# A change to a kernel

A Trainium2 kernel in raw Bass. Each change is traced through the code before it is run; then its result is given, and at the end why.

## The inputs

From the reference program:

~~~python
D_MODEL = 1024
BATCH = 1
SEQ = 512
DEPTH = 2
GRID_W = 64
CTX_LEN = 256
N_MIXERS = 2
N_FNET_LAYERS = (DEPTH + 1) // 2
N_RWKV_LAYERS = DEPTH // 2
N_VRES_LAYERS = N_RWKV_LAYERS - 1
FNET_GROUPS = 4
FNET_GROUP_DIM = D_MODEL // FNET_GROUPS
HEAD_SIZE = 64
N_HEADS = D_MODEL // HEAD_SIZE
D_DECAY_LORA = 64
D_AAA_LORA = 64
D_MV_LORA = 32
D_GATE_LORA = 128
N_DIRS = 2
N_EXPERTS = 16
D_EXPERT = 1024
CAPACITY_FACTOR = 2
NORM_EPS = 1e-6
LNX_EPS = 64e-5
CHUNK = 128
D_MIX = D_MODEL
GMLP_HEADS = 4
GMLP_HEAD_DIM = 64
GMLP_W = GMLP_HEADS * GMLP_HEAD_DIM
SSD_HEADS = 6
SSD_HEAD_DIM = 64
SSD_W = SSD_HEADS * SSD_HEAD_DIM
SSD_GROUPS = 2
SSD_STATE = 64
SSD_CONV = 4
SSD_XBC = SSD_W + 2 * SSD_GROUPS * SSD_STATE
MLA_HEADS = 6
MLA_NOPE = 64
MLA_ROPE = 32
MLA_V = 64
MLA_W = MLA_HEADS * MLA_V
MLA_Q_RANK = 384
MLA_KV_RANK = 256
ROPE_BASE = 10000.0
D_FF = 4 * D_MODEL
EPS = 1e-6
IN_WIDTHS = (2 * GMLP_W, SSD_W, SSD_XBC, SSD_HEADS, MLA_Q_RANK, MLA_KV_RANK, MLA_ROPE)
def setup_inputs(seed=0):
    out = dict(first_inputs(seed))
    for name, value in second_inputs(seed + 1).items():
        if name != "x":
            out[name + "_2"] = value
    return out
def setup_inputs(seed=0):
    import zlib
    import numpy as np
    out = dict(_drawn_inputs(seed))
    spreads = {}
    factors = {'ada_b': 3.055,
     'fnet_bo': 8.0,
     'rw_w1': 3.51,
     'rw_w2': 3.481,
     'rw_lnx_b': 8.0,
     'gmlp_v_norm_g_2': 8.0,
     'gmlp_b_s_2': 8.0,
     'ssd_conv_b_2': 2.832,
     'ssd_norm_g_2': 4.084,
     'mla_q_norm_g_2': 8.0,
     'mla_kv_norm_g_2': 8.0,
     'final_norm_g_2': 2.816}
    for name, (base, spread) in spreads.items():
        noise = np.random.default_rng([zlib.crc32(name.encode()), seed]).standard_normal(out[name].shape)
        drawn = base * np.exp(spread * noise) if base else spread * noise
        out[name] = __import__('jax').numpy.asarray(drawn.astype(out[name].dtype))
    for name, factor in factors.items():
        out[name] = (out[name] * factor).astype(out[name].dtype)
    return out
~~~

## The kernel

This version passes the check below. Parts that the changes do not touch are left out, as marked.

~~~python
import math
from contextlib import ExitStack
import numpy as np
import concourse.bass as bass
from concourse import mybir
F32 = mybir.dt.float32
F32R = mybir.dt.float32r
ALU = mybir.AluOpType
ACT = mybir.ActivationFunctionType
AX = mybir.AxisListType.X
P = 128
D = 1024
KT = D // P
TX, TC = 512, 256
TA = TX + TC
# ... lines 16 to 32 left out
    off, at = 0, {}
# ... lines 34 to 38 left out
        at[name] = off
# ... lines 40 to 44 left out
def weight_plan(a):
# ... lines 46 to 53 left out
    def ada(first, last):
# ... lines 55 to 110 left out
        for half in range(2):
# ... lines 112 to 126 left out
def build(nc, a, out, table):
    marks = {}
    ctx = ExitStack()
    with ctx:
        def sb(name, shape):
            return ctx.enter_context(nc.sbuf_tensor(name, shape, F32))
        def semaphore(name):
            return ctx.enter_context(nc.semaphore(name))
        def both(name, shape):
            with nc.sbuf_tensor(name, shape, F32) as plain:
                pass
            return plain, ctx.enter_context(nc.sbuf_tensor(name + "_rounded", shape, F32R))
        X, X_r = both("X", [P, KT, TA])
        H, H_r = both("H", [P, KT, TA])
        ring, ring_r = both("ring", [P, NSLOT, SLOT])
        vec = sb("vec", [P, NVEC])
        ident = sb("ident", [P, P])
        ones = sb("ones", [P, P])
        bones = sb("bones", [P, P])
        id64 = sb("id64", [P, 64])
        iota = sb("iota", [P, 64])
# ... lines 148 to 160 stand in the diff
            t = of[:, off:off + n]
            if len(dims) == 2:
                return t.rearrange("p (a b) -> p a b", b=dims[1])
            if len(dims) == 3:
                return t.rearrange("p (a b c) -> p a b c", b=dims[1], c=dims[2])
            if len(dims) == 4:
                return t.rearrange("p (a b c d) -> p a b c d", b=dims[1], c=dims[2], d=dims[3])
            return t
        sems = {
            "T": semaphore("tensor_done"), "V": semaphore("vector_done"),
            "A": semaphore("scalar_done"), "G": semaphore("pool_done"),
            "const": semaphore("constants_loaded"), "out": semaphore("output_stored"),
        }
        for i in range(NSLOT):
            sems[f"slot{i}"] = semaphore(f"weight_slot_{i}_loaded")
        for i in range(5):
            sems[f"st{i}"] = semaphore(f"stage_tile_{i}_stored_by_pool")
            sems[f"sa{i}"] = semaphore(f"stage_tile_{i}_stored_by_scalar")
        for i in range(8):
            sems[f"dk{i}"] = semaphore(f"decay_tile_{i}_stored")
        for i in range(4):
            sems[f"sg{i}"] = semaphore(f"gate_tile_{i}_stored")
        sems["wkvc"] = semaphore("scan_constants_loaded")
        for i in range(2, 7):
            sems[f"x{i}"] = semaphore(f"early_expert_weight_{i}_loaded")
        for i in range(2):
            sems[f"ld{i}"] = semaphore(f"chunk_buffer_{i}_loaded")
            for n in range(2):
                sems[f"lv{i}{n}"] = semaphore(f"values_{i}_{n}_loaded")
                sems[f"lf{i + 2 * n}"] = semaphore(f"first_values_{i + 2 * n}_loaded")
# ... lines 191 to 196 stand in the diff
        inputs_in, constants_in, output_out = sems["const"], sems["aux"], sems["out"]
        count = dict.fromkeys(sems, 0)
        waited = {}
        def did(e, ins, name=None, by=1):
            count[e] += by
            if name is not None:
                assert name not in marks, name
                marks[name] = (e, count[e])
        def at(step):
            e, v = table.get(step, ("T", 1)) if not table else table[step]
            return sems[e], v
        def later(eng, step):
            e, v = table.get(step, ("T", 1)) if not table else table[step]
            fresh = waited.get((eng.engine, e), 0) < v
            if fresh:
                waited[eng.engine, e] = v
            return fresh
        def own(eng, e):
            waited[eng.engine, e] = count[e]
            return sems[e], count[e]
# ... lines 217 to 229 left out
        def bank(pe, key):
            while nbank[0] % 8 in pinned:
                nbank[0] += 1
            b = nbank[0] % 8
            nbank[0] += 1
            if owner[b] is not None:
                if later(pe, "free." + owner[b]):
                    pe.wait_ge(*at("free." + owner[b]))
            owner[b] = key
            marks["bank." + key] = ("bank", b)
            return ps[:, b, :]
        def tile(eng, key):
            if later(eng, key):
                eng.wait_ge(*at(key))
            return ps[:, table["bank." + key][1] if table else 0, :]
# ... lines 245 to 249 left out
        place, before, taken = {}, {}, [(-1, None)] * NSLOT
# ... lines 251 to 271 left out
        def split_low(eng, name, e="V", done=vector_done):
# ... lines 273 to 276 left out
            did(e, eng.tensor_tensor(ring_r[:, s, 0:n], ring[:, s, 0:n], ring_r[:, place[name + ".hi"][0], 0:n].bitcast(F32),
                                     ALU.subtract).then_inc(done, 1), "ws." + name)
# ... lines 279 to 283 left out
        def weight(pe, name, of=ring):
# ... lines 285 to 295 left out
        def wkv_first_loads(sp):
# ... lines 297 to 300 left out
            did("wkvc", sp.dma_start(RST, a["rst"]).then_inc(sems["wkvc"], 16), by=16)
            did("wkvc", sp.dma_start(MD[:, :, :], a["md"].rearrange("p (d c) -> p d c", d=2)).then_inc(sems["wkvc"], 16), by=16)
            did("wkvc", sp.dma_start(LM[:, :, :], a["lm"].rearrange("p (d c) -> p d c", d=2)).then_inc(sems["wkvc"], 16), "wkvc", by=16)
# ... lines 304 to 309 left out
            for u, d, c, img, first in steps[0]:
                for n, s, h in chunk_streams(d, False):
                    did(f"ld{d}", sp.dma_start(LD[h, d, n, :].rearrange("p (k t) -> p k t", t=CH),
                                               dram[s][h, :, c * CH:c * CH + CH]).then_inc(sems[f"ld{d}"], 16), by=16)
# ... lines 314 to 321 left out
            for m in range(KT):
                if later(sp, f"go.{m}"):
                    sp.wait_ge(*at(f"go.{m}"))
                did(f"sg{m % 4}", sp.dma_start(*stored("g", m, m % 4, TX)).then_inc(sems[f"sg{m % 4}"], 16), f"s.g.{m}", by=16)
            for u, d, c, img, first in steps[1]:
                value_loads(sp, u, d, c)
        def wkv_loads(sp):
# ... lines 329 to 336 left out
            for n in range(1, len(steps)):
                for u, d, c, img, first in steps[n]:
                    if later(sp, f"til{u - 2}"):
                        sp.wait_ge(*at(f"til{u - 2}"))
                    for i, s, h in chunk_streams(d, img):
                        did(f"ld{d}", sp.dma_start(LD[h, d, i, :].rearrange("p (k t) -> p k t", t=CH),
                                                   dram[s][h, :, c * CH:c * CH + CH]).then_inc(sems[f"ld{d}"], 16), by=16)
# ... lines 344 to 348 left out
        def value_loads(eng, u, d, c):
            sem = f"lv{d}{u // 2 % 2}" if u >= 4 else f"lf{u}"
            for q in range(2):
                did(sem, eng.dma_start(SV[u // 2 % 2][d][q][rows(q), :, :],
                                       values_dram[c * CH:c * CH + CH, :].rearrange("t (j q f) -> t q j f", q=2, f=CH)[:, q]).then_inc(sems[sem], 16), by=16)
            marks[f"lv{u}"] = (sem, count[sem])
        V, A_, T_, G_ = "V", "A", "T", "G"
# ... lines 356 to 405 left out
        def root_scalar(act, tag, segs):
# ... lines 407 to 411 left out
            for s0, sn in segs if tag not in ADA_OF else ():
                t = tile(act, f"{tag}.ss{s0}")
                did(A_, act.activation(rs[:, s0:s0 + sn], t[:, 0:sn], ACT.Abs_reciprocal_sqrt, bias=eps[:, 0:1], scale=1.0 / D).then_inc(scalar_done, 1), f"free.{tag}.ss{s0}")
        def shift_scalar(act, tag, segs, behind=None):
# ... lines 416 to 418 left out
            for k in range(KT):
                if later(act, f"{tag}.g{k}"):
                    act.wait_ge(*at(f"{tag}.g{k}"))
                for i, (s0, sn) in enumerate(segs):
                    did(A_, act.activation(H[:, k, s0:s0 + sn], H[:, k, s0:s0 + sn], ACT.Identity,
                                           bias=ada[:, layer, 24 * n + k, i:i + 1]).then_inc(scalar_done, 1))
# ... lines 425 to 446 left out
        def low_vector(dve, norm, m):
# ... lines 448 to 450 left out
            did(V, dve.tensor_tensor(H_r[:, m, 0:TX], H[:, m, 0:TX], high_tile(norm, m).bitcast(F32), ALU.subtract).then_inc(vector_done, 1), f"{t0}hl{m}")
# ... lines 452 to 462 left out
        def mean_vector(dve, norm, to, tmp=None):
# ... lines 464 to 574 left out
        def gain_vector(dve, layer, n):
# ... lines 576 to 579 left out
            did(V, dve.scalar_tensor_tensor(gsc[:, layer, n, :, :], sc, 1.0,
                                            g.unsqueeze(2).to_broadcast([P, KT, 2]), ALU.add, ALU.mult).then_inc(vector_done, 1))
# ... lines 582 to 682 left out
        def fnet_scalar(act):
            if later(act, "fz"):
                act.wait_ge(*at("fz"))
            for tt in range(6):
                for gg in range(2):
                    if gg:
                        t = tile(act, f"f1.{tt}.{gg}").rearrange("p (g c) -> p g c", c=256)
                        for lo, hi in ((0, P), (P + 1, 2 * P)):
                            did(A_, act.activation(Z[:, tt, 2:4, lo:hi], t[:, :, lo:hi], ACT.Copy).then_inc(scalar_done, 1))
# ... lines 692 to 713 left out
        def fnet_vector(dve):
# ... lines 715 to 717 left out
            for tt in range(6):
                t = tile(dve, f"f1.{tt}.0").rearrange("p (g c) -> p g c", c=256)
                for lo, hi in ((0, P), (P + 1, 2 * P)):
                    did(V, dve.tensor_copy(Z[:, tt, 0:2, lo:hi], t[:, :, lo:hi]).then_inc(vector_done, 1))
# ... lines 722 to 737 left out
            did(V, dve.tensor_tensor(fb, ada[:, 0, 16:24, :], bo, ALU.mult).then_inc(vector_done, 1))
# ... lines 739 to 744 left out
        HT = S(0, 6, D)
# ... lines 746 to 795 left out
        def rest_low(dve, m, n):
            x0, x1, c0, c1 = parts_of(m)[n]
            o = slice(m * P, m * P + P)
            if later(dve, f"rh.{m}.{n}"):
                dve.wait_ge(*at(f"rh.{m}.{n}"))
            did(V, dve.tensor_tensor(YSX_r[:, x0:x1, o], YSX[:, x0:x1, o], RHX[m % 3][:, x0:x1, :].bitcast(F32), ALU.subtract).then_inc(vector_done, 1))
            did(V, dve.tensor_tensor(YSC_r[:, c0:c1, o], YSC[:, c0:c1, o], RHC[m % 3][:, c0:c1, :].bitcast(F32), ALU.subtract).then_inc(vector_done, 1), f"rl.{m}.{n}")
        def gated_low(dve, j):
            if later(dve, f"yh.{j}"):
                dve.wait_ge(*at(f"yh.{j}"))
            did(V, dve.scalar_tensor_tensor(quarters(YSX_r[:, j, :]), quarters(YSX[:, j, :]), GC[:, j:j + 1], YHI(j).bitcast(F32),
                                            ALU.mult, ALU.subtract).then_inc(vector_done, 1), f"yl.{j}")
        HDC = S(18432, 256)
# ... lines 809 to 815 stand in the diff
        AT = scr[0:NE, 20736:20736 + TA]
        AFF = S(21504, 6, NE)
        POST = S(21600, 6, NE)
# ... lines 819 to 822 left out
        RANK = scr[0:NE, 19200 + TA:19200 + 2 * TA]
        POSM = scr[32:32 + NE, 20736:20736 + TA]
        SMX = S(0, 8, TX)
        SMX_r = S(0, 8, TX, of=scr_r)
        SMC_r = S(4096, 4, TC, of=scr_r)
        AB = S(5120, 2, 512)
        sel = S(19200, 12, P)
        def XS(q):
            return H[:, :, :].rearrange("p k t -> p (k t)")[:, 3072 * q:3072 * q + 3072].rearrange(
                "p (k e c) -> p k e c", k=KT, c=96)
# ... lines 833 to 889 left out
        def router_vector(dve, i):
# ... lines 891 to 894 left out
                t = tile(dve, f"z{i}.{s0}")
                did(V, dve.scalar_tensor_tensor(LZ[:, s0:s0 + sn], t[0:NE, 0:sn], FACTOR, small_rs[0:NE, s0:s0 + sn],
                                                ALU.mult, ALU.mult).then_inc(vector_done, 1), f"free.z{i}.{s0}")
# ... lines 898 to 904 stand in the diff
                for half in range(2):
                    ks = range(4 * half, 4 * half + 4)
                    def image():
                        for k in ks:
                            if nm != "d":
                                if later(pe, f"free.xs{i}.{e // 4}.{k}"):
                                    pe.wait_ge(*at(f"free.xs{i}.{e // 4}.{k}"))
                            for n in range(2):
                                w = weight(pe, f"w{nm}{i}.{e}.{half}.{n}")
                                ins = pe.matmul(bx[64 * n:64 * n + 64, :], stat_x(k), w[:, k % 4, :], start=k == 0, stop=k == KT - 1)
                        return ins
                    def context():
                        for k in ks:
                            if nm != "d":
                                if later(pe, f"free.xs{i}.{e // 4}.{k}"):
                                    pe.wait_ge(*at(f"free.xs{i}.{e // 4}.{k}"))
                            for n in range(4):
                                w = weight(pe, f"w{nm}{i}.{e}.{half}.{n // 2}")
# ... lines 923 to 944 left out
            def turn(e):
# ... lines 946 to 948 left out
                for f in range(4):
                    ins = pe.transpose(b[:, f * P:f * P + P], HDX[:, f * P:f * P + P], ident[:, :])
                did(T_, ins.then_inc(tensor_done, 1), f"hx{i}.{e}")
                if i == 0:
                    b = bank(pe, f"hc{i}.{e}")
                    for f in range(2):
                        ins = pe.transpose(b[:, f * P:f * P + P], HDC[:, f * P:f * P + P], ident[:, :])
# ... lines 956 to 961 left out
            for e in range(NE):
                xs = XS((e // 4) % 2)
                def first(nm, between=None):
                    product(nm, e, lambda k: xs[:, k, e % 4, 0:64], lambda k: xs[:, k, e % 4, 64:96], between)
                first("g", (lambda: turn(e - 1)) if e else None)
# ... lines 967 to 974 stand in the diff
            second(NE - 1)
        def experts_scalar(act, i, spread):
            def turned(e):
# ... lines 978 to 999 left out
            for e in range(NE):
# ... lines 1001 to 1009 left out
                if e >= 12:
                    spread(e - 12)
# ... lines 1012 to 1018 left out
                rest_high(act, 0, 0)
            out(NE - 1)
# ... lines 1021 to 1030 stand in the diff
                did(V, dve.tensor_tensor(HDX, t, HDX, ALU.mult).then_inc(vector_done, 1), f"free.ux{i}.{e}")
                if i == 0:
                    t = tile(dve, f"uc{i}.{e}")
                    if later(dve, f"free.gc{i}.{e}"):
# ... lines 1035 to 1042 stand in the diff
                    gated_low(dve, j)
                for j in {12: (0, 1, 2), 13: (3, 4, 5), 15: (6, 8, 9, 10)}.get(e, ()) if i == 0 else ():
                    gated(dve, j)
# ... lines 1046 to 1049 left out
        def moe_tensor(pe, i):
            segs = moe_segs(i)
            ntt = 6 if i == 0 else 4
            for tt in range(ntt):
                if tt == 2:
                    if later(pe, f"aff{i}"):
                        pe.wait_ge(*at(f"aff{i}"))
                    for n, (s0, sn) in enumerate(segs):
# ... lines 1058 to 1061 left out
                for half in range(2):
# ... lines 1063 to 1065 left out
                    did(T_, ins.then_inc(tensor_done, 1), f"ht{i}.{tt}.{half}")
# ... lines 1067 to 1072 left out
            for tt in range(ntt):
                ins = pe.transpose(b[:, tt * NE:tt * NE + NE], POSM[:, tt * P:tt * P + P],
                                   ident[32:32 + NE, 32:32 + NE])
            did(T_, ins.then_inc(tensor_done, 1), f"pt{i}")
            def gather(q):
# ... lines 1078 to 1083 left out
                    pe.wait_ge(*at(f"htl{i}"))
                for k in range(KT):
                    b = bank(pe, f"xs{i}.{q}.{k}")
# ... lines 1087 to 1096 stand in the diff
                for n, pre, j in spread_items(i, part):
                    w, s0 = (TX, 0) if pre == "" else (TC, TX)
# ... lines 1099 to 1105 stand in the diff
                    if later(pe, f"yl.{j}"):
                        pe.wait_ge(*at(f"yl.{j}"))
                    pe.matmul(b, YSX_r[:, j, m * P:m * P + P], SMX_r[:, j, :], start=j == 0, stop=False)
# ... lines 1109 to 1113 left out
            for m in range(KT):
                bx, bc = bank(pe, f"mo0.{m}.0"), bank(pe, f"mo0.{m}.{TX}")
                o = slice(m * P, m * P + P)
                for n, (x0, x1, c0, c1) in enumerate(parts_of(m)):
# ... lines 1118 to 1128 left out
        def moe_scalar(act, i):
# ... lines 1130 to 1133 left out
            for tt in range(ntt):
# ... lines 1135 to 1137 left out
                        did(A_, act.activation(AT[:, s0:s0 + sn], t[0:NE, 0:sn], ACT.Copy).then_inc(scalar_done, 1), f"free.at{i}.{s0}")
                for half in range(2):
                    t = tile(act, f"ht{i}.{tt}.{half}")
# ... lines 1141 to 1146 stand in the diff
                    ada_scalar(act, b, b == ADA_TOPK[1] - 1)
                    if n < ntt:
                        rounded(n)
# ... lines 1150 to 1152 left out
            def spread(part):
# ... lines 1154 to 1160 left out
            experts_scalar(act, i, spread)
# ... lines 1162 to 1171 left out
        def moe_vector(dve, i):
# ... lines 1173 to 1178 left out
            did(V, dve.tensor_tensor(AFF[:, 0:ntt, :], t, MX[:, 0:ntt].unsqueeze(2).to_broadcast([P, ntt, NE]),
                                     ALU.subtract).then_inc(vector_done, 1), f"lg{i}")
# ... lines 1181 to 1187 left out
            did(V, dve.tensor_tensor(AFF[:, 0:ntt, :], AFF[:, 0:ntt, :],
                                     MX[:, 0:ntt].unsqueeze(2).to_broadcast([P, ntt, NE]), ALU.mult).then_inc(vector_done, 1), f"aff{i}")
# ... lines 1190 to 1201 left out
            for s0, sn in segs:
                did(V, dve.tensor_tensor_scan(RANK[:, s0:s0 + sn], ones[0:NE, 0:1].to_broadcast([NE, sn]),
# ... lines 1204 to 1207 left out
            did(V, dve.tensor_scalar(POSM[:, 0:w], RANK[:, 0:w], -1.0, None, ALU.add).then_inc(vector_done, 1), f"posm{i}")
            t = tile(dve, f"pt{i}")
            did(V, dve.tensor_copy(POST[:, 0:ntt, :], t[:, 0:ntt * NE].rearrange("p (t e) -> p t e", e=NE)).then_inc(vector_done, 1), f"free.pt{i}")
# ... lines 1211 to 1218 stand in the diff
                        GM_r[:, tt, 0:4 * c].rearrange("p (e c) -> p e c", c=c),
                        iota[:, 0:c].unsqueeze(1).to_broadcast([P, 4, c]),
                        POST[:, tt, 4 * q:4 * q + 4].unsqueeze(2).to_broadcast([P, 4, c]), ALU.is_equal).then_inc(vector_done, 1))
                marks[f"gm{i}.{q}"] = (V, count[V])
            def take(q):
                xs = XS(q % 2)
                if q >= 2:
                    if later(dve, f"ux{i}.{4 * (q - 2) + 3}"):
                        dve.wait_ge(*at(f"ux{i}.{4 * (q - 2) + 3}"))
# ... lines 1228 to 1230 left out
                for k in range(KT):
                    t = tile(dve, f"xs{i}.{q}.{k}")
                    did(V, dve.tensor_scalar(xs[:, k, :, 0:64], t[:, 0:256].rearrange("p (e c) -> p e c", c=64), ada[:, i, 24 + k, 0:1], None, ALU.add).then_inc(vector_done, 1), None if i == 0 else f"free.xs{i}.{q}.{k}")
                    if i == 0:
# ... lines 1235 to 1240 stand in the diff
                    t = tile(dve, f"pb{i}.{pre}{j}")
                    if later(dve, f"free.ab{i}.{pre}{j}"):
                        dve.wait_ge(*at(f"free.ab{i}.{pre}{j}"))
                    ab = AB[:, n % 2, 0:sn]
# ... lines 1245 to 1251 stand in the diff
            rest_low(dve, 0, 0)
            gated(dve, 7)
            gated(dve, 11)
# ... lines 1255 to 1260 left out
                    rest_low(dve, m + 3, 0)
        def moe_pool(pool, i):
# ... lines 1263 to 1272 stand in the diff
        XJ = S(6144, KT, TA)
        ST = [S(12288 + TA * n, TA) for n in range(10)]
        LH = S(12288 + 10 * TA, 2, TA)
        SQ, RN, AS0, AS1 = ST[5], ST[6], ST[8], ST[9]
        KS = [ST[7], S(12288 + 12 * TA, TA)]
# ... lines 1278 to 1283 left out
        def rw_tensor(pe):
            def xj(j):
                return lambda k, s0, sn: XJ[:, k, s0:s0 + sn]
            def down(tag, wn, j, last_name, of=XJ, between=None):
# ... lines 1288 to 1372 left out
        def shifted(eng, e, done, k):
            def sub(out_, a_, b_):
                did(e, eng.tensor_tensor(out_, a_, b_, ALU.subtract).then_inc(done, 1))
# ... lines 1376 to 1379 left out
            h, to = H[:, k, :], XX[:, k, :]
# ... lines 1381 to 1401 left out
        def rw_vector(dve):
# ... lines 1403 to 1415 left out
            def mix(n, tiles=range(KT)):
                j = order[n]
                to = XX if j == 5 else XJ
# ... lines 1419 to 1433 left out
            for m in range(KT):
# ... lines 1435 to 1438 left out
                if later(dve, f"ks.{m}"):
                    dve.wait_ge(*at(f"ks.{m}"))
# ... lines 1441 to 1448 left out
                for d, AS in ((0, AS0), (1, AS1)):
                    did(V, dve.tensor_scalar(ST[3 + d], AS, col("ka", m), small[:, 32 + m:33 + m], ALU.mult, ALU.add).then_inc(vector_done, 1))
# ... lines 1451 to 1480 left out
        def rw_scalar(act):
            def store_keys(m):
                if later(act, f"kout.{m}"):
                    act.wait_ge(*at(f"kout.{m}"))
                for s, stream in enumerate(("kk", "kka0", "kka1", "kd0", "kd1")):
                    did(f"sa{s}", act.dma_start(*stored(stream, m, s, TA)).then_inc(sems[f"sa{s}"], 16), f"s.{stream}.{m}", by=16)
# ... lines 1487 to 1664 left out
        def chunk_streams(d, img):
            lo, hi, every = slice(0, 64), slice(64, 128), slice(0, 128)
# ... lines 1667 to 1717 left out
        def chunk_scan(dve, u, d, c, img, first):
# ... lines 1719 to 1722 left out
            read = u - 1 if u < 3 else u - 2
# ... lines 1724 to 2207 left out
        def post_tensor(pe):
# ... lines 2209 to 2218 left out
            spread = kept("va.0")
# ... lines 2220 to 2803 left out
        def mix_vector(dve, l):
# ... lines 2805 to 2860 left out
            did(V, dve.tensor_tensor(DEC[:, 0, :].rearrange("p (c h) -> p c h", h=6), ends, a2, ALU.subtract).then_inc(vector_done, 1))
            did(V, dve.tensor_copy(DEC[:, 1, :].rearrange("p (c h) -> p c h", h=6), ends).then_inc(vector_done, 1), f"{t0}dc")
            for h in range(6):
                for c in range(4):
                    did(V, dve.tensor_scalar(WW[:, h, c * P:c * P + P], ABS[:, h, c * P:c * P + P],
                                             AC2[:, 0, 6 * c + h:6 * c + h + 1], 0.0, ALU.subtract, ALU.min).then_inc(vector_done, 1))
                marks[f"{t0}sg_{h}"] = (V, count[V])
            for g in range(2):
                t = tile(dve, f"{t0}cb{g}")
                did(V, dve.tensor_tensor(CB[:, g, :].rearrange("p (c t) -> p c t", t=P), t.rearrange("p (c t) -> p c t", t=P),
                                         CAU2.unsqueeze(1).to_broadcast([P, 4, P]), ALU.mult).then_inc(vector_done, 1), f"free.{t0}cb{g}")
# ... lines 2872 to 2877 left out
            for c in range(4):
                did(V, dve.tensor_tensor(XW[:, 6 * c:6 * c + 6, :], TOK[:, c, 0:384].rearrange("p (h c) -> p h c", c=64),
                                         DEC[:, 0, 6 * c:6 * c + 6].unsqueeze(2).to_broadcast([P, 6, 64]), ALU.mult).then_inc(vector_done, 1))
# ... lines 2881 to 2893 left out
            for m in range(2):
                t = tile(dve, f"{t0}gm{m}").rearrange("p (c t) -> p c t", t=P)
                mm = MIX[:, m, :].rearrange("p (c t) -> p c t", t=P)
                did(V, dve.tensor_tensor(mm, t, GB[:, m, :].unsqueeze(1).to_broadcast([P, 4, P]), ALU.add).then_inc(vector_done, 1), f"free.{t0}gm{m}")
# ... lines 2898 to 2926 left out
            for m in range(3):
                ta = tile(dve, f"{t0}ya{m}")
                to = tile(dve, f"{t0}yo{m}")
                y = MIX[:, 2 + m, :]
                for q in range(2):
                    if later(dve, f"{t0}ea{2 * m + q}"):
                        dve.wait_ge(*at(f"{t0}ea{2 * m + q}"))
                    did(V, dve.tensor_tensor(MIX[rows(q), 2 + m, :], to[rows(q), :], ABS[rows(q), 2 * m + q, :], ALU.mult).then_inc(vector_done, 1))
# ... lines 2935 to 2995 left out
        def low_weights(dve, l, j):
# ... lines 2997 to 3000 left out
            did(V, dve.tensor_tensor(ring_r[:, at_slot, :], ring[:, at_slot, :], WHI[j % 2].bitcast(F32), ALU.subtract).then_inc(vector_done, 1), f"ws.{name}")
        def mlp_tensor(pe, l):
            t0 = f"i{l}."
            for j, (half, kind, i, n, name) in enumerate(mlp_slots(l)):
# ... lines 3005 to 3023 left out
                else:
                    if i == 0:
                        banks = [bank(pe, f"{t0}m2{half}.{4 * n + m}.0") for m in range(4)]
                    for m in range(4):
                        o = slice(m * P, m * P + P)
                        for k in range(4):
                            f = 4 * i + k
                            if later(pe, f"{t0}hb{16 * half + f}"):
                                pe.wait_ge(*at(f"{t0}hb{16 * half + f}"))
# ... lines 3033 to 3037 left out
                        if i == 3:
                            did(T_, ins.then_inc(tensor_done, 1), f"{t0}m2{half}.{4 * n + m}.0")
# ... lines 3040 to 3066 left out
        def mlp_vector(dve, l):
# ... lines 3068 to 3072 left out
            for j, (half, kind, i, n, name) in enumerate(slots):
                if kind == 1:
# ... lines 3075 to 3078 left out
                    for f in (16 * half + 2 * i, 16 * half + 2 * i + 1):
                        if later(dve, f"{t0}hbh{f}"):
                            dve.wait_ge(*at(f"{t0}hbh{f}"))
                        did(V, dve.tensor_tensor(low_tile(f % 16), halves(RL[:, f % 2, :]),
                                                 halves(HBH[:, f % 16, :].bitcast(F32)), ALU.subtract).then_inc(vector_done, 1), f"{t0}hb{f}")
# ... lines 3084 to 3099 left out
        def _(sp):
            def load(dst, src, name):
                did("const", sp.dma_start(dst, src).then_inc(inputs_in, 16), by=16)
            load(vec[:, :], a["vecs"], "c")
            load(ident[:, :], a["ident"], "c")
# ... lines 3105 to 3110 stand in the diff
            for name, src in plan:
                if STOP is not None and not table.get("wf." + name) and table:
                    break
# ... lines 3114 to 3124 left out
                if name in apart:
# ... lines 3126 to 3128 left out
                    did(f"x{apart[name] // 2048}", sp.dma_start(S(apart[name], SLOT), tiled).then_inc(sems[f"x{apart[name] // 2048}"], 16), "w." + name, by=16)
# ... lines 3130 to 3138 left out
                did(f"slot{i}", sp.dma_start(dst, part).then_inc(sems[f"slot{i}"], 16), "w." + name, by=16)
                if name == f"ada.{ADA_HEAD[1] - 1}":
                    for t, nm in ((DFT_C, "dftC"), (DFT_TC, "dftTc"), (DFT_T, "dftT")):
                        did("dft", sp.dma_start(t, a[nm].rearrange("(k p) c -> p k c", p=P)).then_inc(sems["dft"], 16), by=16)
                    marks["dft"] = ("dft", count["dft"])
            for k in range(0, KT, 2):
                if later(sp, f"end.h{k + 1}"):
                    sp.wait_ge(*at(f"end.h{k + 1}"))
                did("out", sp.dma_start(out.rearrange("(k p) t -> p k t", p=P)[:, k:k + 2], H[:, k:k + 2, 0:TX]).then_inc(output_out, 16), by=16)
            sp.wait_ge(sems["out"], count["out"])
# ... lines 3149 to 3195 left out
        def _(dve):
# ... lines 3197 to 3203 left out
            did(V, dve.tensor_scalar(small[:, 32:40], vec[:, VEC["ka"]:VEC["ka"] + 8], -1.0, 1.0, ALU.mult, ALU.add).then_inc(vector_done, 1))
            for st in stages():
# ... lines 3206 to 3209 left out
                elif st == "end":
                    if STOP is None:
                        norm_vector(dve, st, XSEG, vgain("fin2", 0), False)
                    else:
                        if later(dve, "end.sq7"):
                            dve.wait_ge(*at("end.sq7"))
                        did(V, dve.tensor_copy(small[:, 0:1], small[:, 1:2]).then_inc(vector_done, 1), "end.sum")
# ... lines 3217 to 3289 left out
        def _(pool):
            for st in stages():
# ... lines 3292 to 3303 left out
                if st not in ("ada0", "end"):
                    phase(pool, G_, st)
                    if count[G_]:
                        pool.wait_ge(*own(pool, G_))
# ... lines 3308 to 3312 left out
def constants():
# ... lines 3314 to 3332 left out
    s, t = np.arange(64)[:, None], np.arange(64)[None]
    md, lm = [], []
    for d in range(2):
        strict, incl = (s < t, s <= t) if d == 0 else (s > t, s >= t)
        md.append(np.tile(np.concatenate([strict, incl], 1), (2, 1)))
        for l in range(LEVELS):
            lo, hi = (s >> l, t >> l) if d == 0 else (t >> l, s >> l)
            lm.append(np.tile((lo % 2 == 0) & (hi == lo + 1), (2, 1)))
    c["md"] = np.concatenate(md, 1)
    c["lm"] = np.concatenate(lm, 1)
    c["rst"] = np.tile((np.arange(512) % 64 != 0), (P, 1))
    c["rst128"] = np.tile((np.arange(512) % 128 != 0), (6, 1))
    c["neg"] = np.where(i[None] <= i[:, None], 0.0, -1e30)
    c["caus"] = (i[:, None] <= i[None])
    c["sel6"] = (np.arange(6)[:, None, None] == np.arange(6)[None, :, None]) * np.ones((1, 1, P))
    c["sel6"] = c["sel6"].reshape(6, -1)
    inv = np.power(np.float32(10000.0), -np.arange(16, dtype=f) / np.float32(16))
# ... lines 3350 to 3355 stand in the diff
def layout(x):
    c = constants()
    n = {k: np.asarray(v) for k, v in x.items()}
    parts = {
        "norm_g": feature_cols(n["norm_g"].reshape(4, D)), "fnet_bo": feature_cols(n["fnet_bo"]),
        "mix": feature_cols(n["rw_mix"][0]), "w0": feature_cols(n["rw_w0"][0]), "a0": feature_cols(n["rw_a0"][0]),
        "kk": feature_cols(n["rw_kk"]), "ka": feature_cols(n["rw_ka"]), "rk": feature_cols(n["rw_rk"].reshape(1, D)),
# ... lines 3363 to 3367 left out
        "kvg": feature_cols(n["mla_kv_norm_g_2"]), "ssdd": feature_cols(np.repeat(n["ssd_d_2"], 64, axis=1)),
# ... lines 3369 to 3413 left out
~~~

## The check

Each version is built for the chip and then run in the instruction-level simulator with its race detector on. The run must end, and the outputs must be finite and agree with the reference within bounds. A version can fail by a data race, a semaphore race, a deadlock, NaN or inf, wrong values, a read of memory that it has not written, or a refusal by the build. The simulator fills memory that was never written with NaN and refuses most reads of bytes that still belong to an earlier tile.

## Change 1, to the kernel above

~~~diff
--- before.py
+++ after.py
@@ -148,13 +148,16 @@
         eps = sb("eps", [P, 4])
         ada = sb("ada", [P, 2, 48, 2])
         csil = sb("csil", [P, KT, 32])
-        small = sb("small", [P, 256])
+        with nc.sbuf_tensor("small", [P, 256], F32) as small:
+            pass
+        small_index = ctx.enter_context(nc.sbuf_tensor("small_index", [P, 256], mybir.dt.uint32))
         gsc = small[:, 80:144].rearrange("p (l n k c) -> p l n k c", l=2, n=2, c=2)
         SCRW = 22900
         scr, scr_r = both("scr", [P, SCRW])
         ps = ctx.enter_context(nc.psum_tensor("ps", [P, 8, 512], F32))
         dram = {s: nc.dram_tensor(f"st_{s}", (P, KT, TA), F32).ap() for s in STREAMS}
         values_dram = nc.dram_tensor("st_v", (TA, D), F32).ap()
+        tokens_dram = nc.dram_tensor("st_tokens", (TA, D), F32).ap()
         def S(off, *dims, of=scr):
             n = int(np.prod(dims))
             assert off + n <= SCRW, (off, dims)
@@ -191,6 +194,9 @@
         for m in range(KT):
             sems[f"pk{m}"] = semaphore(f"bonus_operands_{m}_loaded")
             sems[f"pv{m}"] = semaphore(f"value_and_gate_{m}_loaded")
+        sems["hs"] = semaphore("tokens_stored")
+        for i in range(1, 4):
+            sems[f"gr{i}"] = semaphore(f"token_rows_{i}_gathered")
         sems["aux"] = semaphore("stage_constants_loaded")
         sems["dft"] = semaphore("dft_tables_loaded")
         tensor_done, vector_done, scalar_done, pool_done = (sems[e] for e in "TVAG")
@@ -809,7 +815,11 @@
         HIC = S(18688, 2, P)
         GM = S(19200, 6, 256)
         GM_r = S(19200, 6, 256, of=scr_r)
-        HTL = S(0, 6, D, of=scr_r)
+        HTL = [[S(6144 + D * tt if tt < 4 else 14336 + D * (tt - 4), D, of=scr_r) for tt in range(6)],
+               [S(D * tt, D, of=scr_r) for tt in range(4)]]
+        NUMBER = small[:, 176:188].rearrange("p (t c) -> p t c", c=2)
+        INDEX = small_index[:, 192:204].rearrange("p (q j) -> p q j", j=4)
+        TOKEN_ROWS = [[S(3072 * n + D * j, D) for j in range(3)] for n in range(2)]
         HTH = [[S(10240 + D * tt if tt < 4 else 16384 + D * (tt - 4), D, of=scr_r) for tt in range(6)],
                [S(14336 + D * tt, D, of=scr_r) for tt in range(4)]]
         WORK = scr[0:NE, 19200:19200 + TA]
@@ -898,7 +908,7 @@
             dve.wait_ge(*own(dve, V))
             for n, (s0, sn) in enumerate(moe_segs(i)):
                 did(V, dve.tensor_scalar(LZ[:, s0:s0 + sn], LZ[:, s0:s0 + sn], RB[:, n:n + 1], None, ALU.add).then_inc(vector_done, 1), f"lz{i}" if n == len(moe_segs(i)) - 1 else None)
-        def experts_tensor(pe, i, gather, spread):
+        def experts_tensor(pe, i, gather, numbers, turn_rows, spread):
             def product(nm, e, stat_x, stat_c, between=None):
                 bx = bank(pe, f"{nm}x{i}.{e}")
                 bc = bank(pe, f"{nm}c{i}.{e}") if i == 0 else None
@@ -967,8 +977,12 @@
                 if e:
                     second(e - 1)
                 first("u")
-                if e % 4 == 0 and e < 12:
+                if i and e % 4 == 2 and e < 12:
                     gather(e // 4 + 1)
+                if i == 0 and e < 3:
+                    numbers(e + 1)
+                if i == 0 and e % 4 == 1 and e < 12:
+                    turn_rows(e // 4 + 1)
                 if e >= 12:
                     spread(e - 12)
             turn(NE - 1)
@@ -1021,10 +1035,12 @@
             if i == 1:
                 gated_high(act, 7)
             marks[f"ys{i}"] = (A_, count[A_])
-        def experts_vector(dve, i, onehot, take, spread):
+        def experts_vector(dve, i, onehot, take, numbers, take_rows, spread):
             for e in range(NE):
-                if e % 4 == 0 and e < 12:
+                if i and e % 4 == 2 and e < 12:
                     onehot(e // 4 + 1)
+                if i == 0 and e < 3:
+                    onehot(e + 1)
                 t = tile(dve, f"ux{i}.{e}")
                 if later(dve, f"free.gx{i}.{e}"):
                     dve.wait_ge(*at(f"free.gx{i}.{e}"))
@@ -1035,8 +1051,12 @@
                         dve.wait_ge(*at(f"free.gc{i}.{e}"))
                     did(V, dve.tensor_tensor(HDC, t[:, 0:256], HDC, ALU.mult).then_inc(vector_done, 1), f"free.uc{i}.{e}")
                 marks[f"hd{i}.{e}"] = (V, count[V])
-                if e % 4 == 0 and e < 12:
+                if i and e % 4 == 2 and e < 12:
                     take(e // 4 + 1)
+                if i == 0 and e < 3:
+                    numbers(e + 1)
+                if i == 0 and e % 4 == 1 and e < 12:
+                    take_rows(e // 4 + 1)
                 if e >= 12:
                     spread(e - 12)
                 for j in {12: (0, 1), 13: (2, 3), 15: (4, 5, 6, 7)}.get(e, ()) if i == 1 else ():
@@ -1087,10 +1107,28 @@
                     for lo, w, tts in ((0, 256, range(4)), (256, 128, (4, 5))) if i == 0 else ((0, 256, range(4)),):
                         for tt in tts:
                             o = slice(k * P, k * P + P)
-                            pe.matmul(b[:, lo:lo + w], HTL[:, tt, o], GM_r[:, tt, 0:w], start=tt == tts[0], stop=False)
+                            pe.matmul(b[:, lo:lo + w], HTL[i][tt][:, o], GM_r[:, tt, 0:w], start=tt == tts[0], stop=False)
                             ins = pe.matmul(b[:, lo:lo + w], HTH[i][tt][:, o], GM_r[:, tt, 0:w], start=False, stop=tt == tts[-1])
                     did(T_, ins.then_inc(tensor_done, 1), f"xs{i}.{q}.{k}")
             gather(0)
+            def numbers(q):
+                if later(pe, f"gm0.{q}"):
+                    pe.wait_ge(*at(f"gm0.{q}"))
+                b = bank(pe, f"ix{q}")
+                for j, (lo, tts) in enumerate(((0, range(4)), (128, range(4)), (0, (4, 5)))):
+                    for tt in tts:
+                        ins = pe.matmul(b[:, 2 * j:2 * j + 2], GM[:, tt, lo:lo + 128], NUMBER[:, tt, :], start=tt == tts[0], stop=tt == tts[-1])
+                did(T_, ins.then_inc(tensor_done, 1), f"ix{q}")
+            def turn_rows(q):
+                if later(pe, f"gr{q}"):
+                    pe.wait_ge(*at(f"gr{q}"))
+                for half in range(2):
+                    for j in range(3):
+                        b = bank(pe, f"xr{q}.{j}.{half}")
+                        for k in range(4):
+                            o = P * (4 * half + k)
+                            ins = pe.transpose(b[:, k * P:k * P + P], TOKEN_ROWS[(q - 1) % 2][j][:, o:o + P], ident[:, :])
+                        did(T_, ins.then_inc(tensor_done, 1), f"xr{q}.{j}.{half}")
             def spread(part):
                 if later(pe, f"sel{i}"):
                     pe.wait_ge(*at(f"sel{i}"))
@@ -1099,7 +1137,7 @@
                     for nm, src, r in (("pb", POSM, 32), ("ab", AT, 0)):
                         b = bank(pe, f"{nm}{i}.{pre}{j}")
                         did(T_, pe.matmul(b[:, 0:w], sel[r:r + NE, n, :], src[:, s0:s0 + w], start=True, stop=True).then_inc(tensor_done, 1), f"{nm}{i}.{pre}{j}")
-            experts_tensor(pe, i, gather, spread)
+            experts_tensor(pe, i, gather, numbers, turn_rows, spread)
             for m in range(KT) if i == 1 else ():
                 b = bank(pe, f"mo1.{m}.0")
                 for j in range(8):
@@ -1141,6 +1179,8 @@
                     did(A_, act.activation(HT[:, tt, 512 * half:512 * half + 512], t, ACT.Identity, scale=RSC[:, tt:tt + 1]).then_inc(scalar_done, 1), f"free.ht{i}.{tt}.{half}")
             def rounded(tt):
                 did(A_, act.activation(HTH[i][tt], HT[:, tt, :], ACT.Copy).then_inc(scalar_done, 1), f"hth{i}.{tt}")
+                if i == 0:
+                    did("hs", act.dma_start(tokens_dram[tt * P:tt * P + P, :], HT[:, tt, :]).then_inc(sems["hs"], 16), "hs" if tt == 5 else None, by=16)
             act.wait_ge(*own(act, A_))
             if i == 0:
                 for n, b in enumerate(range(*ADA_TOPK)):
@@ -1211,8 +1251,9 @@
             dve.wait_ge(*own(dve, V))
             def onehot(q):
                 if q:
-                    if later(dve, f"xs{i}.{q - 1}.{KT - 1}"):
-                        dve.wait_ge(*at(f"xs{i}.{q - 1}.{KT - 1}"))
+                    read = f"ix{q - 1}" if i == 0 and q > 1 else f"xs{i}.{q - 1}.{KT - 1}"
+                    if later(dve, read):
+                        dve.wait_ge(*at(read))
                 for tt in range(ntt):
                     c = CAPX if tt < 4 else CAPC
                     did(V, dve.tensor_tensor(
@@ -1235,6 +1276,23 @@
                         did(V, dve.tensor_scalar(xs[:, k, :, 64:96], t[:, 256:384].rearrange("p (e c) -> p e c", c=32), ada[:, i, 24 + k, 1:2], None, ALU.add).then_inc(vector_done, 1), f"free.xs{i}.{q}.{k}")
             onehot(0)
             take(0)
+            def numbers(q):
+                t = tile(dve, f"ix{q}")
+                did(V, dve.tensor_copy(INDEX[:, q - 1, 0:3], t[:, 0:6:2]).then_inc(vector_done, 1), f"free.ix{q}")
+            def take_rows(q):
+                xs = XS(q % 2)
+                if q >= 2:
+                    if later(dve, f"ux{i}.{4 * (q - 2) + 3}"):
+                        dve.wait_ge(*at(f"ux{i}.{4 * (q - 2) + 3}"))
+                for half in range(2):
+                    ks = slice(4 * half, 4 * half + 4)
+                    for j in range(3):
+                        t = tile(dve, f"xr{q}.{j}.{half}")
+                        to, n, s = (xs[:, ks, 2 * j:2 * j + 2, 0:64], 2, 0) if j < 2 else (xs[:, ks, :, 64:96], 4, 1)
+                        shift = ada[:, i, 24 + 4 * half:28 + 4 * half, s:s + 1].unsqueeze(3).to_broadcast([P, 4, n, P // n])
+                        did(V, dve.tensor_tensor(to, t.rearrange("p (k e c) -> p k e c", k=4, e=n), shift, ALU.add).then_inc(vector_done, 1), f"free.xr{q}.{j}.{half}")
+                    for k in range(4 * half, 4 * half + 4):
+                        marks[f"free.xs0.{q}.{k}"] = (V, count[V])
             def spread(part):
                 for n, pre, j in spread_items(i, part):
                     sn, sm, row = (TX, SMX_r, 0) if pre == "" else (TC, SMC_r, 1)
@@ -1245,7 +1303,7 @@
                     did(V, dve.scalar_tensor_tensor(ab, t[:, 0:sn], col("iop", row), ab, ALU.is_equal, ALU.mult,
                                                     accum_out=GC[:, n:n + 1]).then_inc(vector_done, 1))
                     did(V, dve.tensor_scalar(sm[:, j, :], t[:, 0:sn], col("iop", row), None, ALU.is_equal).then_inc(vector_done, 1), f"free.pb{i}.{pre}{j}")
-            experts_vector(dve, i, onehot, take, spread)
+            experts_vector(dve, i, onehot, take, numbers, take_rows, spread)
             if i == 1:
                 residual_vector(dve, "mo1", segs, (1, 1), NEXT["moe1"])
                 return
@@ -1263,10 +1321,21 @@
             for tt in range(6 if i == 0 else 4):
                 if later(pool, f"hth{i}.{tt}"):
                     pool.wait_ge(*at(f"hth{i}.{tt}"))
-                did(G_, pool.tensor_tensor(HTL[:, tt, :], HT[:, tt, :], HTH[i][tt].bitcast(F32), ALU.subtract).then_inc(pool_done, 1))
+                did(G_, pool.tensor_tensor(HTL[i][tt], HT[:, tt, :], HTH[i][tt].bitcast(F32), ALU.subtract).then_inc(pool_done, 1))
             marks[f"htl{i}"] = (G_, count[G_])
-            if later(pool, f"xs{i}.3.{KT - 1}"):
-                pool.wait_ge(*at(f"xs{i}.3.{KT - 1}"))
+            if i == 0:
+                pool.wait_ge(*own(pool, G_))
+            for q in range(1, 4) if i == 0 else ():
+                for step in ("hs", f"free.ix{q}") + ((f"xr{q - 2}.2.1",) if q >= 3 else ()):
+                    if later(pool, step):
+                        pool.wait_ge(*at(step))
+                for j in range(3):
+                    did(f"gr{q}", pool.indirect_dma_start(
+                        TOKEN_ROWS[(q - 1) % 2][j], None, tokens_dram, bass.IndirectOffsetOnAxis(ap=INDEX[:, q - 1, j:j + 1], axis=0),
+                    ).then_inc(sems[f"gr{q}"], 16), f"gr{q}" if j == 2 else None, by=16)
+            read = "ix3" if i == 0 else f"xs{i}.3.{KT - 1}"
+            if later(pool, read):
+                pool.wait_ge(*at(read))
             for r in (0, 32):
                 did("aux", pool.dma_start(sel[r:r + NE, :, :], a["sel"].rearrange("e (j p) -> e j p", p=P)).then_inc(constants_in, 16), f"sel{i}" if r else None, by=16)
         XX = S(0, KT, TA)
@@ -3105,6 +3174,7 @@
             load(bones[:, :], a["bones"], "c")
             load(id64[:, :], a["id64"], "c")
             load(iota[:, :], a["iota"], "c")
+            load(small[:, 176:188], a["tok"], "c")
             load(X[:, :, 0:TX], a["xT"].rearrange("(k p) t -> p k t", p=P), "c")
             load(X[:, :, TX:TA], a["ctxT"].rearrange("(k p) t -> p k t", p=P), "c")
             marks["const"] = ("const", count["const"])
@@ -3350,6 +3420,7 @@
     ang = np.arange(TX, dtype=f)[None] * inv[:, None].astype(f)
     co, si = np.cos(ang.astype(np.float64)), np.sin(ang.astype(np.float64))
     c["rope"] = np.concatenate([np.concatenate([co, co], 0), np.concatenate([-si, si], 0)], 1)
+    c["tok"] = np.repeat(i[:, None] + P * np.arange(6)[None], 2, axis=1)
     c["iop"] = np.stack([i % 64, i % 32], 1)
     c["selc"] = np.stack([i % 32 == 0, i % 32 == 1], 1)
     return {k: np.ascontiguousarray(v, dtype=f) for k, v in c.items()}
~~~

### Trace

1. The hunks in order.
   - `small` becomes a plain/uint32 pair at one address. `tokens_dram` (768 x 1024, F32) is added.
   - Semaphores `hs` and `gr1`..`gr3` are added.
   - `HTL` becomes a list per layer. `NUMBER` = small 176:188, `INDEX` = small 192:204 and `TOKEN_ROWS` = scr 0:6144 are added.
   - Expert loops: layer 1 gathers move from e=0,4,8 to e=2,6,10. Layer 0 gets `numbers` at e=0,1,2 and row turns at e=1,5,9.
   - PE gets `numbers` (banks `ix`) and `turn_rows` (banks `xr`). ScalarE issues six stores on `hs`. DVE changes the `onehot` wait and gets `numbers` and `take_rows`. Pool gets nine indirect gathers and a new `sel` wait.
   - A constant `tok` is added and loaded.

2. `small` is allocated, released and re-allocated as `small_index`, the idiom `both` uses with equal byte size, so no space grows. `gsc` ends at 144 and the printed uses 0:1 and 32:40 lie below 176. Any other users of columns 176:204 would be among the lines left out. `tok` is `np.repeat(i + P*arange(6), 2, axis=1)`, shape [128, 12], matching `small[:, 176:188]` and the view `(t c)` with c=2. Its load precedes `marks["const"]`, so any wait on that mark covers it; PE's own wait is among the lines left out, though `ident` rides on the same semaphore.

3. New `HTL[0]`: tt 0..3 take 6144:10240, tt 4,5 take 14336:16384. `HTH[0]` takes 10240:14336 and 16384:18432; HT takes 0:6144. HDC starts at 18432 and GM at 19200, so nothing among these overlaps. Could expert outputs land on HTL while it is being read? For layer 0 only `gather(0)` reads HTL, ahead of `experts_tensor` on PE. An output of expert 0 comes from a later PE product, and PE matmuls complete in program order by the Trainium skill's TensorE page. Waiting on that product covers the gather. The early weights at 4096 and up would also collide with the old HT in layer 0, so they point to layer 1. Earlier-stage users of these scr ranges are not printed; Pool enters through `phase`.

4. Stores: `act.wait_ge(*own(act, A_))` stands between the HT writes and `rounded`, so the DMA reads landed bytes. Six increments of 16 give 96, and `"hs" if tt == 5` marks 96 provided tile 5 is last. Waiting for the full sum means every store has landed, which avoids the skill's DMA warning about intermediate values.

5. `numbers(q)`: stationary `GM[:, tt, lo:lo+128]`, moving `NUMBER[:, tt, :]` of [128, 2], output [128, 2] at columns 0, 2, 4.
   - Three accumulation groups share one bank. Does `start` of group 1 spoil group 0? The PSUM page says `first_mm` clears bits and leaves data, and group 0 has already stopped. They run one after another, so it does not.
   - For tt 4,5, 4*c = 128 columns are written and 128 read.
   - The one-hot sum is an integer up to 767 in F32. `tensor_copy` of `t[:, 0:6:2]` into `INDEX[:, q-1, 0:3]` has shape [128, 3] on both sides.

6. GM reuse: `onehot(1)` waits `xs0.0.7`; `onehot(2)` waits `ix1`; `onehot(3)` waits `ix2`. PE waits `gm0.q` before each `numbers`. Pool waits `ix3` before loading `sel` over 19200:20736, after the last GM read. Removing `xs0.3.7` for layer 0 therefore leaves no printed reader uncovered.

7. Pool gathers.
   - q=1 writes rows 0:3072, q=2 3072:6144, q=3 0:3072 again.
   - HT readers are PE-independent here: ScalarE's rounding is covered by `hth0.tt`, the stores by `hs`, Pool's own subtract by `pool.wait_ge(*own(pool, G_))`.
   - q=3 adds `xr1.2.1`; the loop is half outer, j inner, so that is the final transpose of turn 1.
   - Indices are covered by `free.ix{q}`, and INDEX rows are distinct per q.
   - Each `gr{q}` reaches 48 from its own three DMAs, and PE waits 48. No second batch shares the semaphore.
   - Operands: [128, 1024] out, [768, 1024] in, [128, 1] uint32 offsets on axis 0. The issuing engine is GpSimd, which the skill gives for indirect DMA.

8. Do rows arrive in the right expert columns? j=0 holds slots 0..127, two experts of 64; j=1 the next two; j=2 four context groups of 32. `turn_rows` transposes [128, 128] blocks at `P*(4*half+k)`. `take_rows` writes `xs[:, ks, 2j:2j+2, 0:64]` as [P,4,2,64], or `xs[:, ks, :, 64:96]` as [P,4,4,32]. The bank is 512 = 4*2*64 = 4*4*32. The shift broadcasts to the same shape with column 0 for image and 1 for context, as in `take`. That is three free dimensions, which the skill's three 3-D patterns for the two-tensor form fit, and only one input is in PSUM.

9. Could the loops lock? At e=0, DVE runs `onehot(1)` before `ux`; PE runs u, then `numbers(1)`; DVE copies it after the u product. Pool then gathers q=1. At e=1, PE runs `numbers(2)`, then `turn_rows(1)` on `gr1`; DVE takes them in the same order.
   - Banks: with no bank pinned, the sequence gx1, gc1, hx0, hc0, dx0, dc0, ux1, uc1 fills eight, then ix2 takes gx1's and the six xr take gc1 to ux1's. All those products were already issued, and DVE frees ux1 before `numbers(2)`. ScalarE's frees lie partly in omitted lines, but the previous `gather` took eight banks at the same point in the loop.
   - Pool q=3 needs `free.ix3` (e=2) and `xr1.2.1` (e=1); PE needs `gr3` only at e=9. No cycle shows.

10. XS reuse: `take_rows(1)` at e=1 writes the half unused by experts 0..3. `take_rows(2)` at e=5 waits `ux0.3`, and `take_rows(3)` at e=9 waits `ux0.7`. The new `free.xs0.q.k` marks stand at e=1,5,9, before PE needs them at e=4,8,12. Each mark takes `count[V]` after all three writes of its half.

11. Layer 1: gathers at e=2,6,10 give q=1,2,3, needed at e=4,8,12. `take(2)` waits `ux1.3`, issued at e=3. HTL and HTH now stay live to e=10. `SMX` over 0:4096 is written from e=12 on, after DVE waits a `pb` product that PE issues later than gather 3. Does an expert output of e=8 or 9 touch 14336:18432? The layer 1 output addresses are not printed; the layer 0 pieces that fill from 6144 suggest eight tiles ending at 14336, outside HTH.

12. TOKEN_ROWS against `SMX`, `SMC` and `AB` (0:6144): the last transposes are at e=9, and the spread products at e=12 come later on PE, so DVE's wait on their banks orders its overwrite of `SMX` and `SMC`, and ScalarE's wait on the `ab` bank that of `AB`.

13. No fault is found in the printed lines. The riskiest new access is the third gather into rows still being transposed, closed by `f"xr{q - 2}.2.1"` together with `hs` for the first overwrite of HT. The remaining doubts are omitted users of small 176:204, of the new HTL ranges, and of any removed `xs0` mark. The forecast is a pass.

Verdict before the run: it passes the check (chance of passing: 73 in 100).

### Result

The version read memory that it had not written, or went out of bounds.

~~~text
RuntimeError: Attempt to read data for sbuf tensor scr (id: 23) accessed memory that's potentially conflicting with
  - scr_rounded (line 138, 
~~~

## Trying a fix

The message, cut after "scr_rounded (line 138,", says that a read through `scr` met bytes conflicting with `scr_rounded`, the F32R tensor that `both` places at the same addresses. `onehot` writes its mask through `GM_r`, a view of `scr_r`. The new `numbers` then reads those bytes as `GM[:, tt, lo:lo + 128]`, a view of `scr`. The wait on `gm0.{q}` orders the two but does not change which tensor owns the bytes. That matmul line sets the refusal off. The repair must read the mask through its writer's tensor while staying F32 beside `NUMBER`: `GM_r[...].bitcast(F32)`, as `HTH[i][tt].bitcast(F32)` already does. Writing the mask through `GM` instead would break `gather`, which reads `GM_r`. `TOKEN_ROWS`, `HT` and `INDEX` are each written and read through one tensor, so no other printed place has the slip.

~~~diff
--- before.py
+++ after.py
@@ -1118,5 +1118,5 @@
                 for j, (lo, tts) in enumerate(((0, range(4)), (128, range(4)), (0, (4, 5)))):
                     for tt in tts:
-                        ins = pe.matmul(b[:, 2 * j:2 * j + 2], GM[:, tt, lo:lo + 128], NUMBER[:, tt, :], start=tt == tts[0], stop=tt == tts[-1])
+                        ins = pe.matmul(b[:, 2 * j:2 * j + 2], GM_r[:, tt, lo:lo + 128].bitcast(F32), NUMBER[:, tt, :], start=tt == tts[0], stop=tt == tts[-1])
                 did(T_, ins.then_inc(tensor_done, 1), f"ix{q}")
             def turn_rows(q):
~~~

The matmul now reads the mask through `scr_rounded`, which owns the bytes, and both operands stay F32. The mask holds only 0 and 1, so rounding to F32R loses nothing and the token numbers up to 767 stay exact. No count, wait or address changes. The remaining risk is a second fault hidden behind this one: an omitted user of `small` 176:204 or of the new `HTL` ranges, or a race around the gathers. A pass is likelier than not. Chance of passing: 80 in 100.

The patched version passed the check.

The run confirms that reading the one-hot table through `GM_r[...].bitcast(F32)` removes the refusal, and that no second fault hid behind it in the simulator; the patched version was not run on a chip. The patch meets the ownership rule by changing the name of the read. Addresses, waits and values stay the same, so the program computes what it did before and the check is quiet. It gives up nothing of the change.

## Why change 1 failed

The rule that decides the case comes from the check: most reads of bytes are refused unless they go through the tensor that last wrote them, even where two tensors share one address. Before the change the printed reader of the one-hot table, `gather`, used `GM_r`, the writer's own name, and no printed line read the plain `GM`.

A chip would not be harmed by this read: the bytes are ordered by `gm0.q` and hold `is_equal` results of 0 or 1. Not run on a chip.

The trace in hindsight. Step 5 missed the fault. It quotes "stationary `GM[:, tt, lo:lo+128]`" and tests groups, shapes and integer exactness, but never asks under which name those bytes were written. Step 6 follows `GM` reuse by waits alone and treats `GM` and `GM_r` as one buffer, although step 2 had named the idiom of `both`, which places two tensors at one address.

The printed code showed the fault, so step 13's "No fault is found in the printed lines" is false. The passing gather read the table as `GM_r[:, tt, 0:w]`, and elsewhere rounded data needed as F32 is read under the rounded name, as in `high_tile(norm, m).bitcast(F32)` and `YHI(j).bitcast(F32)`.

Step 9's "same point in the loop" is true of the place within a trip, not of the trip: the previous layer 0 `gather` stood after `first("u")` on trips 0, 4 and 8, whereas `turn_rows` runs on 1, 5 and 9. That played no part in the failure.

To carry over. When a change adds a reader of memory that has two tensors at one address, such as a plain and a rounded one, find the last writer and check that the read uses that writer's tensor, with `.bitcast(F32)` if that tensor is the rounded one and F32 is needed. Ordering by semaphores does not settle this check.
